# A change to a kernel

A Trainium2 kernel in raw Bass. Each change is traced through the code before it is run; then its result is given, and at the end why.

## The inputs

From the reference program:

~~~python
D_MODEL = 1024
BATCH = 1
SEQ = 512
DEPTH = 1
EPS = 1e-6
A_HEAD_DIM = 64
A_HEADS_PER_GROUP = 4
A_GROUPS = ((128, 1), (512, 4), (2048, 16))
A_HEADS = A_HEADS_PER_GROUP * len(A_GROUPS)
A_WIDTH = A_HEADS * A_HEAD_DIM
A_OUT = A_HEADS_PER_GROUP * A_HEAD_DIM
A_ROT_DIM = A_HEAD_DIM // 4
A_ROPE_THETA = 500000.0
B_HEADS = 8
B_NOPE = 64
B_ROPE = 32
B_QK = B_NOPE + B_ROPE
B_V = 64
B_Q_RANK = 512
B_KV_RANK = 256
B_ROPE_THETA = 10000.0
B_BLOCK = 128
B_OUT = B_HEADS * B_V
D_FF = 4 * D_MODEL
IN_A = 3 * A_WIDTH
IN_B = B_Q_RANK + B_KV_RANK + B_ROPE
IN_G = 2 * D_MODEL
IN_TOTAL = IN_A + IN_B + IN_G
CHUNK = 64
Q_BLOCK = 128
NEG_BIG = -1e30
EXP_CLIP = 60.0
D_MIX = D_MODEL
N_MIXERS = 4
GROUP_W = D_MIX // N_MIXERS
S5_CH = 16
S5_GROUPS = GROUP_W // S5_CH
S5_STATE = 64
S5_DT_MIN = 1e-3
S5_DT_MAX = 1e-1
HG_HEADS = 4
HG_DH = GROUP_W // HG_HEADS
FOX_HEADS = 4
FOX_DH = GROUP_W // FOX_HEADS
ML_HEADS = 4
ML_DH = GROUP_W // ML_HEADS
ML_CONV = 4
F32 = jnp.float32
def setup_inputs(seed=0):
    out = dict(first_inputs(seed))
    for name, value in second_inputs(seed + 1).items():
        if name != "x":
            out[name + "_2"] = value
    return out
def setup_inputs(seed=0):
    import zlib
    import numpy as np
    out = dict(_drawn_inputs(seed))
    spreads = {}
    factors = {'b_gate': 7.981,
     's5_lambda_re_2': 64.0,
     's5_c_re_2': 2.726,
     'mix_gain_2': 5.301,
     'ln_mix_pre_2': 3.481,
     'ln_mix_post_2': 4.694,
     'ln_ffn_pre_2': 4.369,
     'ln_ffn_post_2': 22.994,
     's5_b_re_2': 2.791,
     's5_b_im_2': 2.947,
     's5_c_im_2': 5.696}
    for name, (base, spread) in spreads.items():
        noise = np.random.default_rng([zlib.crc32(name.encode()), seed]).standard_normal(out[name].shape)
        drawn = base * np.exp(spread * noise) if base else spread * noise
        out[name] = jnp.asarray(drawn.astype(out[name].dtype))
    for name, factor in factors.items():
        out[name] = (out[name] * factor).astype(out[name].dtype)
    return out
~~~

## The kernel

This version passes the check below. Parts that the changes do not touch are left out, as marked.

~~~python
from contextlib import ExitStack
import numpy as np
import concourse.bass as bass
from concourse import mybir
ALU = mybir.AluOpType
ACT = mybir.ActivationFunctionType
AX = mybir.AxisListType
F32 = mybir.dt.float32
BF16 = mybir.dt.bfloat16
F32R = mybir.dt.float32r
P = 128
S = 512
T = S // P
D = 1024
KD = D // P
EPS = 1e-6
KB = 1024
DH = 64
# ... lines 19 to 21 left out
B_HEADS = 8
B_QK = 96
# ... lines 24 to 42 left out
    def __init__(self, sem):
        self.sem = sem
        self.base = 0
# ... lines 46 to 48 left out
    def __init__(self, hi, lo):
        self.hi, self.lo = hi, lo
# ... lines 51 to 83 left out
    def sig(name):
        if name not in k.sems:
            k.sems[name] = Signal(ctx.enter_context(nc.semaphore(name)))
        return k.sems[name]
    k.sig = sig
# ... lines 89 to 100 left out
    def __init__(self, src, at=0, per=1, row=0):
        self.src, self.at, self.per, self.row = src, at, per, row
class Weights:
    def __init__(self, pieces, before):
        self.pieces = pieces
        self.n = sum(p.src.shape[1] if p.per == 1 else p.per * p.src.shape[2] for p in pieces)
        self.landed = before + 16 * len(pieces)
def add_weights(k, *pieces):
    g = len(k.chunks)
    before = k.chunks[g - SLOTS].landed if g >= SLOTS else 0
    k.chunks.append(Weights(pieces, before))
def columns_of(d, name, chunks, per, width, a, b, beside=None):
# ... lines 113 to 194 left out
    def __init__(self, eng, signal):
        self.eng, self.s = eng, signal
# ... lines 197 to 201 left out
    def __init__(self, k, at):
        self.k = k
        self.gain = k.sb("op_gain", at[0], [P, D])
        self.xn = k.sb("op_xn", at[1], [P, 2, D])
        self.junk = k.sb("op_junk", at[2], [P, D])
        self.poles_act, self.poles_dve = s5_poles(k)
        self.ms, self.rs, self.half = k.stat[:, 0:2 * T], k.stat[:, 2 * T:3 * T], k.stat[:, 3 * T:3 * T + 1]
        (self.cols_in, self.ident_in, self.spread, self.gained, self.sumsq, self.mean, self.root, self.scaled, self.turned,
         self.high, self.low, self.low_pool) = (k.sig("op_" + n) for n in (
             "cols", "ident", "spread", "gained", "sumsq", "mean", "root", "scaled", "turned", "high", "low", "low_pool"))
    def banks(self, t):
        return [self.k.pb[4 + t % 2 * 2 + c] for c in range(2)]
    def sync(self, sp):
        k, d = self.k, self.k.d
        for t in range(T):
            sp.dma_start(k.h[:, t, :], d["x"][t * P:(t + 1) * P, :]).then_inc(k.x_in[t].sem, 16)
        issue_chunks(k, sp, SLOTS)
        consts = ((k.identb[:, :], "identb"), (k.mask_band[:, :], "mask_band"),
                  (k.mask_d4[:, :], "mask_d4"), (k.mask_d16[:, :], "mask_d16"),
                  (k.mask_row[:, :], "mask_row"), (k.mask_col[:, :], "mask_col"),
                  (k.mask_lev[:, :, :], "mask_lev"), (k.ropeA[:, :, :, :], "ropeA"),
                  (k.ropeB[:, :, :], "ropeB"))
        for dst, name in consts:
            sp.dma_start(dst, d[name]).then_inc(k.c_in.sem, 16)
        sp.wait_ge(k.c_in.sem, 16 * len(consts))
# ... lines 227 to 338 left out
        k.sig(n) for n in ("norm_sumsq", "norm_root", "norm_scaled", "norm_turned", "norm_evac_act", "norm_evac_dve"))
# ... lines 340 to 401 left out
def stage_gemm(k, steps, evac, owner=None, act_each=None, dve_each=None, dve_tail=None, pool=None,
               needs=(), closing=None, opening=None, begun=0, sync=None, ahead=LEAD, pe_tail=None):
    nc = k.nc
    done, free_act, free_dve = (k.sig(n) for n in ("gemm_done", "gemm_free_act", "gemm_free_dve"))
# ... lines 406 to 409 left out
    end = chunks[-1] + 1
# ... lines 411 to 512 left out
    free_act.base, free_dve.base = a, v
# ... lines 514 to 520 left out
    def __init__(self, k, steps, evac, rounds):
        self.k, self.steps, self.evac, self.rounds, self.steps_on_pe = k, steps, evac, rounds, rounds
        self.done, self.free = k.sig("beside_done"), k.sig("beside_free")
        note_freed(k, steps, self.done)
        self.first, self.end = steps[0][0], steps[-1][0] + 1
        self.units = [(i, u) for i in range(len(steps)) for u in range(2)]
# ... lines 527 to 530 left out
    def sync(self, sp):
        issue_chunks(self.k, sp, self.end + SLOTS)
# ... lines 533 to 567 left out
class LatentNorms:
    def __init__(self, k, qc, kvc, kb_junk):
        self.k = k
        self.parts = [(qc[:, :, :], 512, k.stat[:, 0:T], k.stat[:, T:2 * T]),
                      (kvc[:, :, :], 256, k.stat[:, 2 * T:3 * T], k.stat[:, 3 * T:4 * T])]
        self.half = k.stat[:, 4 * T:5 * T]
        self.junk = k.sb("norm_junk", kb_junk, [P, 512])
        self.sq, self.mean, self.root = (k.sig("norm_" + n) for n in ("sumsq", "mean", "root"))
# ... lines 576 to 598 left out
class GatesAndTurns:
    early = True
    def __init__(self, k, steps, evac, turns, order, rounds):
        self.k, self.steps, self.evac, self.turns, self.order, self.rounds = k, steps, evac, turns, order, rounds
        self.steps_on_pe = max(rounds) + 1
        self.done, self.free = k.sig("beside_done"), k.sig("beside_free")
        self.turned, self.high, self.low = (k.sig("norm_" + n) for n in ("turned", "evac_act", "evac_dve"))
        note_freed(k, steps, self.done)
        self.first, self.end = steps[0][0], steps[-1][0] + 1
        self.place = {x: n for n, x in enumerate(order)}
    def bank(self, x):
        return self.k.pb[6 + self.place[x] % 2]
# ... lines 611 to 617 stand in the diff
    def pool(self, pool):
        pass
    def unit(self, pe, kind, n, half):
        k, x = self.k, (kind, n)
# ... lines 622 to 647 left out
    def keep(self, act, r):
        for kind, n, half in self.rounds.get(r, ()):
            if kind == "turn":
                _, f, dst, gain = self.turns[n]
                act.wait_ge(self.turned.sem, self.turned.base + n + 1)
                self.k.nc.scalar.mul(dst.hi[:, f, :], self.bank((kind, n))[:, :], gain).then_inc(self.high.sem, 1)
# ... lines 654 to 656 left out
        for kind, n, half in self.rounds.get(r, ()):
# ... lines 658 to 666 left out
        for kind, n, half in self.rounds.get(r, ()):
            if kind == "gate" and half and (n % 2 or n == 14):
                split(self.k, eng, min(self.steps[n][0] + 1 + LEAD, self.end + LEAD))
    def next_tiles(self, pe, exps):
        pe.wait_ge(*exps)
        pe.wait_ge(self.low.sem, self.low.base + 4)
        wait_chunk(self.k, pe, self.up[0][0])
        for _, _, out, pairs, first, last in self.up:
            products(self.k, out, pairs, first, last).then_inc(self.k.sig("gemm_done").sem, 1)
# ... lines 676 to 680 left out
def stage_attention(k, batches, scale, bufs_kb, sums_kept=False, beside=None, paired=False):
    nc = k.nc
    nb = len(batches)
    scored, negmax, expd, turned, ev_act, ev_dve, mixed, out_free = (
        k.sig(n) for n in ("att_scored", "att_negmax", "att_exp", "att_turned", "att_ptT_act", "att_ptT_dve",
                           "att_mixed", "att_out"))
# ... lines 687 to 689 left out
    ns = max(len(b["segs"]) for b in batches)
    mx = k.sb(f"mx{k.att_n}", bufs_kb + 8, [P, nb, ns])
    nm = k.sb(f"nm{k.att_n}", bufs_kb + 8.5, [P, nb, ns])
# ... lines 693 to 704 stand in the diff
            def scores(i):
                b = batches[i]
                if i >= 2:
                    pe.wait_ge(expd.sem, expd.base + i - 1)
                for (c0, c1), parts in zip(b["segs"], b["scores"]):
                    for m, (a, r, lo, hi, *row) in enumerate(parts):
# ... lines 711 to 714 left out
            def scores_of_pair(i):
                if i:
                    pe.wait_ge(expd.sem, expd.base + i)
# ... lines 718 to 727 left out
            def turn(i):
                b = batches[i]
                pe.wait_ge(expd.sem, expd.base + i + 1)
# ... lines 731 to 736 left out
            def mix(i):
# ... lines 738 to 740 left out
                if i >= 2:
                    pe.wait_ge(out_free.sem, out_free.base + i - 1)
# ... lines 743 to 762 left out
            if paired and beside.early:
                beside.next_tiles(pe, (expd.sem, expd.base + nb))
# ... lines 765 to 785 left out
        def _(act):
            def exponentials(i):
# ... lines 788 to 795 left out
                e.then_inc(expd.sem, 1)
            for i in range(0, nb + 1, 2) if paired and beside.early else ():
                beside.keep(act, i - 2)
                beside.keep(act, i - 1)
                if i < nb:
                    exponentials(i)
# ... lines 802 to 807 stand in the diff
                if i < nb:
# ... lines 809 to 811 left out
                if i < nb:
# ... lines 813 to 827 left out
        def _(dve):
# ... lines 829 to 840 left out
            def normalise(j):
                b = batches[j]
                m = len(b["segs"])
                dve.wait_ge(expd.sem, expd.base + j + 1)
                link(nc.vector.reciprocal(li[:, j, 0:m], ls[:, j, 0:m]))
                dve.wait_ge(mixed.sem, mixed.base + j + 1)
                if m == 1:
                    nc.vector.tensor_scalar(b["out"], k.pb[4 + j % 2][:, 0:DH], li[:, j, 0:1], None,
                                            ALU.mult).then_inc(out_free.sem, 1)
                else:
                    nc.vector.tensor_tensor(
                        b["out"], k.pb[4 + j % 2][:, 0:m * DH].rearrange("p (m e) -> p m e", m=m),
                        li[:, j, 0:m].unsqueeze(2).to_broadcast([P, m, DH]), ALU.mult).then_inc(out_free.sem, 1)
            for i in range(0, nb + 2, 2) if paired else ():
                if beside.early:
                    beside.lows(dve, i - 2)
                    beside.lows(dve, i - 1)
                if i < nb:
                    maximum(i)
                    maximum(i + 1)
# ... lines 861 to 866 stand in the diff
                        beside.dve(dve, i + 1)
# ... lines 868 to 870 left out
                if i < nb:
# ... lines 872 to 891 left out
def latent_scores(k, qT, kT, n):
    t, h = n // 2 % T, 2 * (n // (2 * T)) + n % 2
    k.nc.tensor.matmul(k.pb[4 + n % 4][:, :], qT[0:B_QK, h, t * P:(t + 1) * P], kT[0:B_QK, h, :],
                       start=True, stop=True).then_inc(k.sig("att_scored").sem, 1)
def stage_latent_attention(k, qT, kT, v, oT, sync, after):
    nc = k.nc
    nb, steps, scale = T * B_HEADS, T * B_HEADS // 2, B_QK ** -0.5
    probs = k.sb("mla_probs", 185, [P, 4, S])
    probsT = k.sb("mla_probsT", 195, [P, 4, S])
    mx, nm, ls, li = (k.sb("mla_" + n, 193 + i / 4, [P, nb]) for i, n in enumerate(("max", "negmax", "sum", "inverse")))
    scored, negmax, expd, scaled, turned, copied, mixed, high, low = (
# ... lines 903 to 905 left out
    with nc.Block() as block:
# ... lines 907 to 910 left out
        def _(pe):
# ... lines 912 to 917 stand in the diff
                if n >= 2:
# ... lines 919 to 923 left out
            def mix(s):
# ... lines 925 to 947 left out
                products(k, out, pairs, True, True).then_inc(k.sig("gemm_done").sem, 1)
        @block.scalar
        def _(act):
            def exponential(n):
# ... lines 952 to 954 left out
                nc.scalar.activation(probs[:, n % 4, :], SCORES[n % 4][:, :], ACT.Exp, bias=nm[:, n:n + 1], scale=scale,
                                     accum_out=ls[:, n:n + 1]).then_inc(expd.sem, 1)
# ... lines 957 to 1017 left out
def stage_turn(k, items, before=None, sync=None, norms=None, gates=None, begun=0, pe_tail=None):
# ... lines 1019 to 1083 left out
    ev_act.base, ev_dve.base = a, v
# ... lines 1085 to 1094 left out
    def __init__(self, k, tag, g, lhs, phases, gain_name, at, pre=None, part=None, needs=None, out=None, aside=None,
                 ahead=None, lead=None):
        self.k, self.first, self.lhs, self.phases, self.pre = k, g, lhs, phases, pre
        self.end = g + 2 * len(phases)
        self.lead = lead
        self.part, self.needs, self.out, self.aside = part, needs or {}, out, aside
        self.ahead, self.ahead_done = ahead or ((), None)
# ... lines 1102 to 1129 left out
    def sync(self, sp, after=None):
# ... lines 1131 to 1327 left out
        def add(t):
            dve.wait_ge(self.root.sem, self.root.base + per * t + 1)
            for c in range(2):
                h = k.h[:, t, self.cols(c)]
                dve.wait_ge(self.scaled.sem, self.scaled.base + 2 * t + c + 1)
                v.scalar_tensor_tensor(out=h, in0=self.z[:, self.cols(c)], scalar=self.rs[:, t:t + 1], in1=h,
                                       op0=ALU.mult, op1=ALU.add).then_inc(self.added.sem, 1)
# ... lines 1335 to 1413 left out
def gemm(k, g, kt, per, tiles, j, banks=range(8)):
    steps = []
    for k0 in range(0, kt, per):
        k1 = min(k0 + per, kt)
        for n, (m, cols, lhs, rhs, (c0, width, row)) in enumerate(tiles):
            pairs = []
            for f in range(k0, k1):
                w = slot(k, g, (f - k0) * row + c0, (f - k0) * row + c0 + width)
                pairs.append((lhs(f) if lhs else w, rhs(f) if rhs else w))
            steps.append((g, j + n, k.pb[banks[(j + n) % len(banks)]][0:m, 0:cols], pairs, k0 == 0, k1 == kt))
        g += 1
    return steps, j + len(tiles), g
# ... lines 1426 to 1431 left out
def first_block(k):
# ... lines 1433 to 1438 left out
    kpe = k.sb("kpe", 152, [P, T, 32])
    kpT = k.sb("kpT", 185, [32, S])
    gates = k.sb("gates", 152.5, [P, 16, S])
    steps, dst, j = [], [], 0
# ... lines 1443 to 1459 left out
    stage_gemm(k, steps, evac_a, opening=opening, act_each=opening.poles("act"), dve_each=opening.poles("dve"), ahead=1)
# ... lines 1461 to 1465 left out
    items = [([qk[:, g_, t, f * P:(f + 1) * P] for t in range(T)], P, qk[:, g_, :, f * P:(f + 1) * P], None, T if g_ else 0)
# ... lines 1467 to 1474 left out
    steps, j = [], 0
# ... lines 1476 to 1485 left out
    rounds = {0: (2,), 2: (3, 4), 4: (5,), 6: (6, 7), 8: (8,)}
    rounds = {r: [("gate", n, half) for n in ns for half in range(2)] for r, ns in rounds.items()}
    rounds.update({10 + 2 * n: [("gate", 9 + n, 0), ("gate", 9 + n, 1)] + ([("turn", n, 0)] if n < 6 else [])
                   for n in range(7)})
    beside = GatesAndTurns(k, steps, evac_gates, turns, order, rounds)
    norms = LatentNorms(k, qc, kvc, 195)
    stage_turn(k, items, rope_a, sync=beside.sync_begun, norms=norms, gates=beside)
    norms.close()
    oA = k.sb("oA", 195, [P, 3, T, 260])
    batches = []
    for grp, pair, t in [(grp, pair, None) for grp in (1, 2) for pair in range(2)] + [
            (0, pair, t) for pair in range(2) for t in range(T)]:
        for h in (2 * pair, 2 * pair + 1):
# ... lines 1499 to 1508 left out
            else:
# ... lines 1510 to 1512 left out
                batches.append(dict(
                    segs=[(0, w)],
                    scores=[[(q[:, t, :], kk[:, a:b, :], 0, w),
                             (k.identb[:, :], k.mask_band[:, m0:m0 + w], 0, w)]],
# ... lines 1517 to 1526 stand in the diff
        s, j, g = gemm(k, g, 4, 4, uq, j)
        steps += s
    s, j, g = gemm(k, g, 2, 2, token_tiles(lambda perm, f, t: kvcT[:, f, t * P:(t + 1) * P],
# ... lines 1530 to 1533 left out
    def evac_b(who, eng, j, ps):
        t, half = j % 4, (j // 4) % 2
        if j < 8:
            return scaled(who, qB[:, t, half * 4:half * 4 + 4, :].rearrange("p h e -> p (h e)"), ps, norms.root_of(0, t))
# ... lines 1538 to 1544 stand in the diff
    def turn_outputs(pe, release):
        pe.wait_ge(mix.ready.sem, mix.ready.base + 5)
        for f, (srcs, *_) in enumerate(items[0:2]):
# ... lines 1548 to 1554 stand in the diff
    k.gain_rows = k.d["scratch"][0].rearrange("s n -> (s n)")[0:3 * D].rearrange("(i n) -> i n", i=3)
    def keep_rows(sp):
        sp.dma_start(k.gain_rows.rearrange("i (f e) -> (i f) e", e=P), rows[:, 0:P]).then_inc(k.rows_kept.sem, 16)
        sp.wait_ge(k.rows_kept.sem, 16)
    qTb = k.sb("qTb", 104, [P, 8, S])
    kTb = k.sb("kTb", 120, [P, 8, S])
    items.append(([k.cols[:, pre:pre + 24]] * T, 24, rows[:, :], None))
# ... lines 1562 to 1568 stand in the diff
    mixT = k.split("mixT", 16, [P, KD, S], 32)
    ga, gb = k.sb("gated_a", 185, [P, KD, S]), k.sb("gated_b", 104, [P, 2, S])
    steps, j = [], 0
    s, j, g = gemm(k, g, 2, 2, feature_tiles(mixAT, range(0, D, P), D), j)
# ... lines 1573 to 1577 left out
    free, summed, high, ended = k.sig("gemm_free_dve"), k.sig("gated_sum"), k.sig("gated_high"), k.sig("gated_low")
# ... lines 1579 to 1589 left out
    def add(pool):
        for f in range(KD):
            pool.wait_ge(free.sem, free.base + KD + f + 1)
            nc.gpsimd.tensor_tensor(ga[:, f, :], ga[:, f, :], gb[:, f % 2, :], ALU.add).then_inc(summed.sem, 1)
    def split_sum(act, j):
        if j < 2 * KD:
            nc.scalar.activation(gates[:, j, :], gates[:, j, :], ACT.Sigmoid).then_inc(gate_made.sem, 1)
# ... lines 1597 to 1600 left out
    def last_low(dve):
        low(dve, KD - 2)
        low(dve, KD - 1).then_inc(ended.sem, 1)
    k.s5_in = S5Inputs(k)
    begun, _, _ = gemm(k, g + 4, KD, 8, feature_tiles(k.xT, (0, P), 2 * P), 0)
    closing = Closing(k, "mix1", g, lambda f, t: mixT[:, f, t * P:(t + 1) * P], FULL_DEPTH, "norm_mix_post",
                      (108, 112, 116, 128, 120), pre=0, aside=k.s5_in, ahead=(begun, k.sig("gemm_done")),
                      needs={(0, 0): (free.sem, free.base + KD + 6), (1, 0): (ended.sem, ended.base + 1)})
    stage_gemm(k, steps, gated, lambda j: "dve", act_each=split_sum, dve_tail=last_low, pool=add, closing=closing,
               begun=len(after[0:3]))
# ... lines 1611 to 1620 left out
    steps, j, needs, tile = [], 0, {}, []
    for part in range(MLP1_PARTS):
# ... lines 1623 to 1631 left out
        tile += [("up", part, f) for f in range(H)]
# ... lines 1633 to 1641 left out
    up = [i for i, x in enumerate(tile) if x[0] == "up"]
    taken = k.sig("gemm_free_dve").base
    begun2, _, _ = gemm(k, g + 4, KD, 8, feature_tiles(k.xT, (0, P), 2 * P), 0, range(4))
    closing = Closing(k, "mlp1", g, lambda f, t: hid[:, f, t * P:(t + 1) * P], FULL_DEPTH, "norm_mlp_post",
                      (152, 120, 124, 156, 104), pre=1, part=y, ahead=(begun2, k.sig("proj2_done")),
                      needs={(0, 0): (k.sig("gemm_free_dve").sem, taken + up[-5] + 1),
                             (1, 0): (k.sig("gemm_free_dve").sem, taken + up[-1] + 1)})
    def evac_ff(who, eng, j, ps):
        kind, part, f = tile[j]
# ... lines 1651 to 1662 left out
    stage_gemm(k, steps, evac_ff, lambda j: "both" if tile[j][0] == "up" else "dve", needs=needs,
               pool=s5_powers(k, er, ei, 166), closing=closing, begun=len(begun))
    k.g = closing.end
    k.s5_powers = er, ei
# ... lines 1667 to 1675 stand in the diff
        self.oc, self.t2 = k.sb("oc", 185, [P, T, 256]), k.sb("combtmp", 189, [P, T, 256])
        self.w3, self.mxw, self.sumw = (k.sb("w3", 193, [P, 3, T, 4]), k.sb("mxw", 193.25, [P, T, 4]),
                                        k.sb("sumw", 193.5, [P, T, 4]))
# ... lines 1679 to 1702 stand in the diff
            v.tensor_tensor(oA[:, 0, :, 256 + 2 * pair:258 + 2 * pair], a, b, ALU.subtract).then_inc(self.ready.sem, 1)
    def rope_key(self, dve):
        link, kpe = Chain(dve, self.k.sig("dve_chain")), self.kpe
        cos, sin = self.k.ropeB[:, :, 0:16], self.k.ropeB[:, :, 16:32]
        link(rotate(self.k, dve, kpe[:, :, 0:16], kpe[:, :, 16:32], cos, sin, [self.tmpk[:, i] for i in range(4)]))
        link(self.k.nc.vector.tensor_copy(self.kB[:, :, :, DH:96], kpe[:, :, :].unsqueeze(2).to_broadcast([P, T, 8, 32])))
    def weights(self, dve):
        v = self.k.nc.vector
        link = Chain(dve, self.k.sig("dve_chain"))
        dve.wait_ge(self.back.sem, 32)
        ls = [s[:, :, 256:260] for s in self.sources()]
        link(v.tensor_tensor(self.mxw[:, :, :], ls[0], ls[1], ALU.max))
        link(v.tensor_tensor(self.mxw[:, :, :], self.mxw[:, :, :], ls[2], ALU.max))
        for i in range(3):
            v.tensor_tensor(self.w3[:, i], ls[i], self.mxw[:, :, :], ALU.subtract).then_inc(self.done.sem, 1)
# ... lines 1718 to 1728 left out
    def add(self, dve, i):
        v, oc, t2 = self.k.nc.vector, self.oc, self.t2
        link = Chain(dve, self.k.sig("dve_chain"))
        dst = (oc if i == 0 else t2)[:, :, :].rearrange("p t (h e) -> p t h e", h=4)
        link(v.tensor_tensor(dst, self.sources()[i][:, :, 0:256].rearrange("p t (h e) -> p t h e", h=4),
                             self.w3[:, i].unsqueeze(3).to_broadcast([P, T, 4, DH]), ALU.mult))
        if i == 1:
            link(v.tensor_tensor(oc[:, :, :], oc[:, :, :], t2[:, :, :], ALU.add))
        elif i == 2:
            v.tensor_tensor(oc[:, :, :], oc[:, :, :], t2[:, :, :], ALU.add).then_inc(self.ready.sem, 1)
            dve.wait_ge(self.ready.sem, self.ready.base + 5)
# ... lines 1740 to 1773 stand in the diff
    fm = k.sb("fm", 104, [P, 14, S])
# ... lines 1775 to 1787 left out
    end = stage_recurrent(k, side)
    begun, _, _ = gemm(k, g + 4, KD, 8, feature_tiles(k.xT, (0, P), 2 * P), 0)
    closing = Closing(k, "mix2", g, end.operand, FULL_DEPTH, "ln_mix_post_2", (176, 142, 150, 180, 196), pre=2, lead=end,
                      ahead=(begun, k.sig("gemm_done")))
# ... lines 1792 to 1796 left out
    steps, j, needs, tile, n = [], 0, {}, [], 0
    for part, tiles in enumerate(FF2_PARTS):
# ... lines 1799 to 1816 left out
    def evac_glu(who, eng, j, ps):
        kind, n, f = tile[j]
# ... lines 1819 to 1832 left out
        if j < len(tile) and tile[j][0] == "up":
# ... lines 1834 to 1836 left out
        if j and tile[j - 1][0] == "up":
# ... lines 1838 to 1896 left out
    def __init__(self, k):
        self.k = k
        self.br, self.bi = k.sb("s5_b_re", 166, [P, 8, 32]), k.sb("s5_b_im", 167, [P, 8, 32])
        self.bb = k.sb("s5_bb", 168, [P, 2, 8, 32])
        self.bt = k.sb("s5_bt", 170, [P, 2, 8, 32])
        self.bT = k.sb("s5_bT", 160, [P, 2, 2, P])
        self.cT = k.sb("s5_cT", 162, [P, 3, 8, 32])
        self.p_in, self.scaled, self.turned = (k.sig(n) for n in ("s5_in", "s5_scaled", "s5_turned"))
# ... lines 1905 to 1968 left out
def stage_proj2(k, g):
# ... lines 1970 to 1979 left out
    done, copied = k.sig("proj2_done"), k.sig("proj2_copied")
    steps, j, first = [], 0, g
# ... lines 1982 to 1992 left out
    n_tiles, end = j, g
# ... lines 1994 to 1999 left out
    gates = k.hg_gates
# ... lines 2001 to 2021 left out
    with nc.Block() as block:
# ... lines 2023 to 2028 left out
        def _(pe):
            def inject(*units):
                if units[0] == 0:
                    pe.wait_ge(copied.sem, copied.base + 2)
                else:
                    pe.wait_ge(taken.sem, taken.base + units[0])
                for c in range(2):
                    for n in units:
                        q = 32 * (n % 4)
                        mm = nc.tensor.matmul(BU[n][c][:, :], bT[q:q + 32, c, n // 4, :], uT[q:q + 32, n // 4, :],
                                              start=True, stop=True, tile_position=(q, 0))
                        if c == 1:
                            mm.then_inc(bu.sem, 1)
# ... lines 2042 to 2052 left out
            for i, (c, j, out, pairs, start, last) in enumerate(steps):
                if i < 2:
# ... lines 2055 to 2060 stand in the diff
                    project(4, 5)
                if c not in seen:
                    seen.add(c)
                    n = c - first - 2
                    if n == 3:
# ... lines 2066 to 2072 stand in the diff
                    wait_chunk(k, pe, c)
                if start and held[j] is not None:
                    pe.wait_ge(copied.sem, copied.base + held[j] + 1)
                elif start and j >= j_tm:
# ... lines 2077 to 2084 left out
        def _(act):
            split_hi(k, act, first + LEAD)
            for j in range(n_tiles):
# ... lines 2088 to 2099 left out
                if j == n_tiles - 3:
                    act.wait_ge(prod.sem, prod.base + 7)
                    gates.parts(act)
                if j == n_tiles - 2:
# ... lines 2104 to 2110 stand in the diff
            link = Chain(dve, k.sig("dve_chain"))
            def unit(n):
# ... lines 2113 to 2146 left out
                                   op0=ALU.mult, op1=ALU.add)
# ... lines 2148 to 2154 stand in the diff
                    link(v.scalar_tensor_tensor(out=cv[:, f, i:], in0=x[:, 0:S - i],
# ... lines 2156 to 2182 left out
class GateRows:
    def __init__(self, k):
# ... lines 2185 to 2194 left out
        self.parts = [k.sb(f"rows_split{i}", kb, [P, 2, S], F32R) for i, kb in enumerate((156, 112, 108))]
        self.moved, self.ones, self.split = k.sig("rows_moved"), k.sig("rows_ones"), k.sig("rows_parts")
        self.low, self.log, self.made, self.turned = (k.sig("rows_" + n) for n in ("low", "log", "made", "turned"))
    def sync(self, sp):
        k = self.k
        sp.wait_ge(self.split.sem, self.split.base + 3)
        sp.wait_ge(self.ones.sem, self.ones.base + 3)
        for dst, row, i in ((k.f_left, 0, 0), (k.f_right, 2, 1), (k.m_row, 0, 2)):
            for p in range(2):
                sp.dma_start(plain(dst[row + p::32, :]), plain(self.parts[i][0:4, p, :])).then_inc(self.moved.sem, 16)
# ... lines 2205 to 2210 left out
    def logs(self, act):
        k, e = self.k, self.e
        act.wait_ge(self.low.sem, self.low.base + 1)
        k.nc.scalar.activation(e[0:4, :, :], e[0:4, :, :], ACT.Exp).then_inc(self.log.sem, 1)
        act.wait_ge(self.log.sem, self.log.base + 1)
        k.nc.scalar.activation(e[0:4, :, :], e[0:4, :, :], ACT.Ln, bias=1.0).then_inc(self.log.sem, 1)
    def small(self, dve):
        k, v, e, m = self.k, self.k.nc.vector, self.e[0:4, :, :], self.mn[0:4, :, :]
        link = Chain(dve, k.sig("dve_chain"))
        z = k.grow[0:4, 0::2, :]
        v.memset(self.zero[0:4, :], 0.0)
        v.tensor_scalar(m, z, 0.0, None, ALU.min)
        v.scalar_tensor_tensor(out=e, in0=z, scalar=-1.0, in1=z, op0=ALU.mult, op1=ALU.min).then_inc(self.low.sem, 1)
# ... lines 2224 to 2241 left out
        for part, (row, sign) in zip(self.parts, self.sources()):
# ... lines 2243 to 2246 left out
        for part, (row, sign) in zip(self.parts, self.sources()):
# ... lines 2248 to 2274 left out
class HgrnGates:
# ... lines 2276 to 2279 left out
        self.part, self.X = (k.sb("hg_gate_" + n, at, [P, 4, 256])[:, :, :] for n, at in (("part", 172), ("x", 124)))
# ... lines 2281 to 2287 left out
        self.low, self.log, self.neg, self.exp, self.weighed, self.log2, self.sigm, self.ready = (
            k.sig("hg_gate_" + n) for n in ("low", "log", "neg", "exp", "weighed", "log2", "sigmoid", "ready"))
# ... lines 2290 to 2293 left out
    def negative(self, dve):
        dve.wait_ge(self.low.sem, self.low.base + 1)
        self.k.nc.vector.tensor_scalar(self.X, self.z, -1.0, 60.0, ALU.mult, ALU.min).then_inc(self.neg.sem, 1)
    def bound_ends(self, dve):
        k, v, lbt = self.k, self.k.nc.vector, self.lbt
        link = Chain(dve, k.sig("dve_chain"))
        dve.wait_ge(self.lb_exp.sem, self.lb_exp.base + 1)
        link(v.reciprocal(lbt[:, 1, :], lbt[:, 0, :]))
        link(v.tensor_tensor(lbt[:, 1, :], lbt[:, 1, :], lbt[:, 0, :], ALU.mult))
        link(v.tensor_tensor(lbt[:, 2, :], lbt[:, 1, :], lbt[:, 1, :], ALU.subtract))
        link(v.tensor_scalar(lbt[:, 2, :], lbt[:, 2, :], 0.0, None, ALU.max))
        v.tensor_scalar(lbt[:, 3, :], lbt[:, 2, :], -1.0, 1.0, ALU.mult, ALU.add).then_inc(self.lb.sem, 1)
    def pool(self, pool, converted, root_of_squares):
        k, g, z, X, kk = self.k, self.k.nc.gpsimd, self.z, self.X, self.kk
# ... lines 2308 to 2310 left out
        pool.wait_ge(self.log.sem, self.log.base + 4)
        g.tensor_tensor(self.part, self.part, X, ALU.add).then_inc(self.low.sem, 1)
# ... lines 2313 to 2325 left out
        x.then_inc(self.ready.sem, 1)
        root_of_squares(pool)
    def parts(self, act):
        self.k.nc.scalar.activation(self.part, self.z, ACT.Relu, scale=-1.0).then_inc(self.log.sem, 1)
    def magnitudes(self, act):
        a = self.k.nc.scalar
# ... lines 2332 to 2341 stand in the diff
        act.wait_ge(self.neg.sem, self.neg.base + 1)
        self.k.nc.scalar.activation(self.X, self.X, ACT.Exp).then_inc(self.exp.sem, 1)
    def logs2(self, act):
        act.wait_ge(self.weighed.sem, self.weighed.base + 1)
        self.k.nc.scalar.activation(self.X, self.X, ACT.Ln, bias=1.0).then_inc(self.log2.sem, 1)
    def sigmoid(self, act):
        self.k.nc.scalar.activation(self.kk[:, :, :], self.k.fm[:, 4:6, :], ACT.Sigmoid,
                                    scale=-1.0).then_inc(self.sigm.sem, 1)
    def sums(self, dve):
        dve.wait_ge(self.ready.sem, self.ready.base + 1)
# ... lines 2352 to 2359 left out
class FoxSide:
    early = False
    def __init__(self, k, g):
# ... lines 2363 to 2377 left out
        self.done, self.free = k.sig("side_done"), k.sig("side_free")
        self.given, self.cubed, self.sigmoid, self.gelu, self.high, self.low, self.gated = (
            k.sig("s5_" + n) for n in ("y", "cubed", "sigmoid", "gelu", "gelu_high", "gelu_low", "gated"))
        self.summed, self.conv_sigmoid = k.sig("conv_summed"), k.sig("conv_sigmoid")
        self.hg = k.hg_gates
        self.order = (("tm", 0), ("tm", 1), ("glu", 0), ("glu", 1), ("tm", 2), ("tm", 3), ("gm", 0), ("gm", 1))
        self.at = {x: n for n, x in enumerate(self.order)}
        self.rounds = {1: (("tm", 0, 0, 2), ("tm", 0, 1, 2)), 2: (("tm", 1, 0, 2),), 3: (("tm", 1, 1, 2),),
                       4: (("glu", 0, 0, 2), ("glu", 0, 1, 2)), 5: (("glu", 1, 0, 2), ("glu", 1, 1, 2)),
                       6: (("tm", 2, 0, 2),), 7: (("tm", 2, 1, 2),), 8: (("tm", 3, 0, 2), ("tm", 3, 1, 2)),
                       9: (("gm", 0, 0, 4),), 10: (("stat", 0, 0, 1), ("gm", 0, 1, 4)), 11: (("gm", 0, 2, 4),),
                       12: (("spread", 0, 0, 1), ("gm", 0, 3, 4)), 14: (("gm", 1, 0, 4), ("gm", 1, 1, 4)),
                       15: (("gm", 1, 2, 4),), 16: (("gm", 1, 3, 4),)}
# ... lines 2391 to 2394 left out
    def sync(self, sp):
        issue_chunks(self.k, sp, self.g + 3 + SLOTS)
# ... lines 2397 to 2410 left out
    def pe(self, pe, r):
        k, g = self.k, self.g
        for kind, i, part, parts in self.rounds.get(r, ()):
# ... lines 2414 to 2444 left out
            else:
                wait_chunk(k, pe, g if kind == "tm" else g + 2)
                w = KD // parts
                mm = products(k, self.bank(n)[:, 0:256] if kind == "tm" else self.bank(n)[:, :],
                              self.pairs[kind, i][w * part:w * part + w], part == 0, part == parts - 1)
            if part == parts - 1:
                mm.then_inc(self.done.sem, 1)
    def act(self, act, r):
# ... lines 2453 to 2459 stand in the diff
            ps = self.bank(n)
            act.wait_ge(self.done.sem, self.done.base + n + 1)
            if kind == "tm":
                x = a.copy(k.tm[:, 0, i, :], ps[:, 0:256])
            elif kind == "glu":
# ... lines 2465 to 2468 left out
        if r == 1:
            act.wait_ge(self.cubed.sem, self.cubed.base + 1)
            a.activation(self.t1[:, :, :], self.t1[:, :, :], ACT.Sigmoid,
                         scale=2.0 * float(np.sqrt(2.0 / np.pi))).then_inc(self.sigmoid.sem, 1)
        elif r == 2:
            act.wait_ge(self.gelu.sem, self.gelu.base + 1)
# ... lines 2475 to 2485 stand in the diff
            act.wait_ge(self.gated.sem, self.gated.base + 1)
# ... lines 2487 to 2489 left out
        elif r == 11:
# ... lines 2491 to 2494 left out
    def dve(self, dve, r):
# ... lines 2496 to 2505 left out
        elif r == 2:
            dve.wait_ge(self.sigmoid.sem, self.sigmoid.base + 1)
            v.tensor_tensor(self.gT[:, :, :], yS[:, :, :], t1[:, :, :], ALU.mult).then_inc(self.gelu.sem, 1)
        elif r == 3:
# ... lines 2510 to 2524 stand in the diff
                link(v.scalar_tensor_tensor(out=cv[:, f, i:], in0=x[:, 0:S - i],
# ... lines 2526 to 2557 left out
def stage_fox(k, g):
    batches = []
# ... lines 2560 to 2572 left out
    stage_attention(k, batches, 1.0, 158, beside=side, paired=True)
# ... lines 2574 to 2578 left out
    hg = side.hg
    b, kk = hg.b, hg.kk
    end = MixerEnd(k, acc_of=116)
    X = k.sb("hg_x", 32, [P, 2, 2, S])
# ... lines 2583 to 2595 left out
    nl, steps = len(halves), 2 * T
# ... lines 2597 to 2738 left out
            def logs(n):
                h, u = step_of(n)
                c0 = u * P
                if n:
                    pe.wait_ge(dec.sem, dec.base + n)
                nc.tensor.matmul(LOGS[:, c0:S], k.f_right[32 * h:32 * h + 2, 0:P], k.m_row[32 * h:32 * h + 2, c0:S],
                                 start=True, stop=False, tile_position=(32 * h, 0), skip_group_check=True)
                nc.tensor.matmul(LOGS[:, c0:c0 + P], k.identb[:, :], k.mask_col[:, :], start=False,
                                 stop=True, skip_group_check=True).then_inc(dm.sem, 1)
# ... lines 2748 to 3047 left out
    parts = {"mix_pre": columns(x["norm_mix_pre"]), "b_gate": columns(x["b_gate"]),
             "q_norm": columns(x["mla_q_norm"]), "kv_norm": columns(x["mla_kv_norm"]),
             "mlp_pre": columns(x["norm_mlp_pre"]), "mix_pre2": lb("ln_mix_pre_2"),
             "ffn_pre2": lb("ln_ffn_pre_2"), "mix_gain2": lb("mix_gain_2"),
             "hg_lb": lb("hgrn_lb_logits_2"),
             "conv_w": np.ascontiguousarray(x["mlstm_conv_w_2"][0].reshape(4, 4, P).transpose(2, 1, 0).reshape(P, 16)),
# ... lines 3054 to 3109 left out
~~~

## The check

Each version is built for the chip and then run in the instruction-level simulator with its race detector on. The run must end, and the outputs must be finite and agree with the reference within bounds. A version can fail by a data race, a semaphore race, a deadlock, NaN or inf, wrong values, a read of memory that it has not written, or a refusal by the build. The simulator fills memory that was never written with NaN and refuses most reads of bytes that still belong to an earlier tile.

## Change 1, to the kernel above

~~~diff
--- before.py
+++ after.py
@@ -611,7 +611,13 @@
     def released(self, x):
         kind, n = x
         return (self.free.sem, self.free.base + n + 1) if kind == "gate" else (self.low.sem, self.low.base + n + 1)
-    def sync(self, sp):
+    def sync(self, sp, normalised):
+        issue_chunks(self.k, sp, self.end)
+        sp.wait_ge(*normalised)
+        self.combine.send(sp)
+        issue_chunks(self.k, sp, self.end + 2)
+        sp.wait_ge(self.done.sem, self.done.base + len(self.steps))
+        self.combine.fetch(sp)
         issue_chunks(self.k, sp, self.end + SLOTS)
     def sync_begun(self, sp):
         issue_chunks(self.k, sp, self.first + 1 + SLOTS)
@@ -693,12 +699,17 @@
     ls = k.sb(f"ls{k.att_n}", bufs_kb + 9, [P, nb, ns])
     li = k.sb(f"li{k.att_n}", bufs_kb + 9.5, [P, nb, ns])
     chain = k.sig("dve_chain")
+    combine = beside.combine if beside is not None and beside.early else None
+    if combine is not None:
+        combine.mx, combine.nm, combine.ls = mx, nm, ls
     def width(b):
         return b["segs"][-1][1]
     with nc.Block() as block:
         @block.sync
         def _(sp):
-            if beside is not None:
+            if beside is not None and beside.early:
+                beside.sync(sp, (out_free.sem, out_free.base + 8))
+            elif beside is not None:
                 beside.sync(sp)
         @block.tensor
         def _(pe):
@@ -802,6 +813,12 @@
                     exponentials(i + 1)
                 beside.splits(split_hi, act, i - 2)
                 beside.splits(split_hi, act, i - 1)
+                if i == 12:
+                    act.wait_ge(expd.sem, expd.base + 8)
+                    combine.logs(act, 0, 8)
+                elif i == nb - 2:
+                    act.wait_ge(expd.sem, expd.base + nb)
+                    combine.logs(act, 8, nb)
                 if i < nb:
                     evac("act", act, i)
             for i in range(0, nb + 1, 2) if paired and not beside.early else ():
@@ -861,6 +878,10 @@
                 if beside.early:
                     beside.splits(split_lo, dve, i - 2)
                     beside.splits(split_lo, dve, i - 1)
+                    if i == 14:
+                        combine.group_sums(dve)
+                    elif i == nb:
+                        combine.pair_sums(dve)
                 else:
                     beside.dve(dve, i)
                     if i < nb:
@@ -912,6 +933,7 @@
             def scores(n):
                 if n >= 4:
                     pe.wait_ge(expd.sem, expd.base + n - 3)
+                if n:
                     latent_scores(k, qT, kT, n)
             def turn(n):
                 pe.wait_ge(scaled.sem, scaled.base + n + 1)
@@ -1517,10 +1539,11 @@
                     values=[[v[:, grp, u, h * DH:(h + 1) * DH] for u in range(a, b)]],
                     out=oA[:, grp, t, h * DH:(h + 1) * DH]))
     uq = token_tiles(lambda perm, f, t: qcT[:, f, t * P:(t + 1) * P], [(0, 384, 0)], 384)
-    beside.up = gemm(k, g, 4, 4, uq, 0)[0][0:2]
-    shares = stage_attention(k, batches, DH ** -0.5, 185, True, beside, paired=True)
+    beside.up = gemm(k, g, 4, 4, uq, 0)[0][0:1]
     qB = k.sb("qB", 24.25, [P, T, 8, 96])
     kB = k.sb("kB", 140, [P, T, 8, 96])
+    mix = beside.combine = Combine(k, oA, qB, kB, kpe)
+    stage_attention(k, batches, DH ** -0.5, 185, True, beside, paired=True)
     vB = k.sb("vB", 36.25, [P, T, 8, DH])
     steps, dst, j = [], [], 0
     for _ in range(2):
@@ -1538,7 +1561,6 @@
         kv = ps.rearrange("p (h e) -> p h e", h=4)
         scaled(who, kB[:, t, half * 4:half * 4 + 4, 0:DH], kv[:, :, 0:DH], norms.root_of(1, t))
         return scaled(who, vB[:, t, half * 4:half * 4 + 4, :], kv[:, :, DH:], norms.root_of(1, t))
-    mix = Combine(k, oA, shares, qB, kB, kpe)
     mixAT = k.split("mixAT", 16, [P, 2, S], 20)
     pre = COLS["mlp_pre"][0]
     items = [([mix.oc[:, t, f * P:(f + 1) * P] for t in range(T)], P, mixAT[:, f, :], None) for f in range(2)]
@@ -1548,7 +1570,7 @@
             pe.wait_ge(*release[8 + f])
             turn_tokens(k, f, srcs, P).then_inc(k.sig("turn_done").sem, 1)
     stage_gemm(k, steps, evac_b, lambda j: "dve" if j % 2 and j < 8 else "act", act_each=mix.act, dve_each=mix.dve,
-               sync=mix.sync, ahead=1, begun=2, pe_tail=turn_outputs)
+               ahead=1, begun=1, pe_tail=turn_outputs)
     mix.close()
     rows = k.sb("pre_gains", 44.25, [24, S])
     k.rows_kept = k.sig("rows_kept")
@@ -1562,7 +1584,7 @@
     for h in range(B_HEADS):
         items.append(([qB[:, t, h, :] for t in range(T)], 96, qTb[0:96, h, :], None))
         items.append(([kB[:, t, h, :] for t in range(T)], 96, kTb[0:96, h, :], None))
-    stage_turn(k, items, begun=2, pe_tail=lambda pe: [latent_scores(k, qTb, kTb, n) for n in range(4)])
+    stage_turn(k, items, begun=2, pe_tail=lambda pe: latent_scores(k, qTb, kTb, 0))
     oBT = k.split("oBT", 136, [P, 4, S], 144)
     after, _, _ = gemm(k, g, 2, 2, feature_tiles(mixAT, range(0, D, P), D), 0)
     stage_latent_attention(k, qTb, kTb, vB, oBT, keep_rows, after[0:3])
@@ -1667,9 +1689,8 @@
     return None
 W_OA = 260
 class Combine:
-    def __init__(self, k, oA, shares, qB, kB, kpe):
+    def __init__(self, k, oA, qB, kB, kpe):
         self.k, self.oA, self.qB, self.kB, self.kpe = k, oA, qB, kB, kpe
-        self.mx, self.nm, self.ls = shares
         self.logged, self.ready = k.sig("act_chain"), k.sig("combine_ready")
         self.sent, self.back, self.done, self.exp = (k.sig("combine_" + n) for n in ("sent", "back", "done", "exp"))
         self.nat = k.sb("natA", 16, [P, 2, T, W_OA])
@@ -1679,24 +1700,31 @@
         self.tmpq, self.tmpk = k.sb("ropetmpq", 195, [P, 4, T, 8, 16]), k.sb("ropetmpk", 46.5, [P, 4, T, 16])
         self.evac_act = k.sig("gemm_free_act")
         self.evac_base = self.evac_act.base
-    def sync(self, sp):
+        self.evac_dve = k.sig("gemm_free_dve")
+        self.evac_dve_base = self.evac_dve.base
+    def send(self, sp):
         d, oA = self.k.d, self.oA
-        sp.wait_ge(self.ready.sem, self.ready.base + 4)
+        sp.wait_ge(self.ready.sem, self.ready.base + 2)
         for t in range(T):
             for i in range(2):
                 sp.dma_start(d["scratch"][i, t::T, :], oA[:, 1 + i, t, :]).then_inc(self.sent.sem, 16)
+    def fetch(self, sp):
         sp.wait_ge(self.sent.sem, 16 * 2 * T)
         for i in range(2):
-            sp.dma_start(self.nat[:, i, :, :], d["scratch"][i].rearrange("(t p) n -> p t n", p=P)).then_inc(self.back.sem, 16)
-    def logs(self, act):
-        self.k.nc.scalar.activation(self.mx[:, :, :], self.ls[:, :, :], ACT.Ln).then_inc(self.logged.sem, 1)
-    def log_sums(self, dve):
+            sp.dma_start(self.nat[:, i, :, :],
+                         self.k.d["scratch"][i].rearrange("(t p) n -> p t n", p=P)).then_inc(self.back.sem, 16)
+    def logs(self, act, a, b):
+        self.k.nc.scalar.activation(self.mx[:, a:b, :], self.ls[:, a:b, :], ACT.Ln).then_inc(self.logged.sem, 1)
+    def group_sums(self, dve):
         v, oA = self.k.nc.vector, self.oA
         dve.wait_ge(self.logged.sem, self.logged.base + 1)
         for grp in (1, 2):
             at = slice(4 * grp - 4, 4 * grp)
             v.tensor_tensor(oA[:, grp, :, 256:260].rearrange("p t h -> p h t"), self.mx[:, at, :], self.nm[:, at, :],
                             ALU.subtract).then_inc(self.ready.sem, 1)
+    def pair_sums(self, dve):
+        v, oA = self.k.nc.vector, self.oA
+        dve.wait_ge(self.logged.sem, self.logged.base + 2)
         for pair in range(2):
             at = slice(8 + 8 * pair, 16 + 8 * pair)
             a, b = (x[:, at, 0].rearrange("p (t h) -> p t h", h=2) for x in (self.mx, self.nm))
@@ -1740,34 +1768,31 @@
     def rope_query(self, dve):
         k, qB = self.k, self.qB
         dve.wait_ge(self.evac_act.sem, self.evac_base + 4)
+        dve.wait_ge(self.evac_dve.sem, self.evac_dve_base + 4)
         cos, sin = k.ropeB[:, :, 0:16], k.ropeB[:, :, 16:32]
         Chain(dve, k.sig("dve_chain"))(rotate(
             k, dve, qB[:, :, :, 64:80], qB[:, :, :, 80:96], cos.unsqueeze(2).to_broadcast([P, T, 8, 16]),
             sin.unsqueeze(2).to_broadcast([P, T, 8, 16]), [self.tmpq[:, i] for i in range(4)]))
     def act(self, act, j):
-        if j == 0:
-            self.logs(act)
-        if j == 6:
+        if j == 4:
             act.wait_ge(self.done.sem, self.done.base + 3)
             self.k.nc.scalar.activation(self.w3[:, :, :, :], self.w3[:, :, :, :], ACT.Exp).then_inc(self.exp.sem, 1)
     def dve(self, dve, j):
         if j == 0:
-            self.log_sums(dve)
-        elif j == 1:
             self.rope_key(dve)
-        elif j == 5:
+        elif j == 2:
             self.weights(dve)
-        elif j == 6:
+        elif j == 4:
             self.sums(dve)
             self.add(dve, 0)
-        elif j in (7, 8):
-            self.add(dve, j - 6)
-        elif j == 10:
+        elif j in (5, 6):
+            self.add(dve, j - 4)
+        elif j == 8:
             self.rope_query(dve)
     def close(self):
         self.done.base += 3
         self.exp.base += 1
-        self.logged.base += 1
+        self.logged.base += 2
         self.ready.base += 5
 def second_block(k, out):
     nc, g = k.nc, k.g
@@ -2055,6 +2080,8 @@
                     continue
                 if i == 10:
                     rows.read(pe)
+                if i == 12:
+                    inject(4, 5)
                 if i in (10, 14):
                     project(i // 2 - 5, i // 2 - 4)
                 if i == j_tm + 6:
@@ -2066,7 +2093,7 @@
                         rows.turn(pe)
                     if n == 8:
                         project(6)
-                    if n in (0, 2, 4):
+                    if n in (0, 2):
                         inject(n, n + 1)
                     if n in (6, 7):
                         inject(n)
@@ -2104,7 +2131,7 @@
                     act.wait_ge(summed.sem, summed.base + 2)
                     gates.magnitudes(act)
             split_hi(k, act, end + LEAD)
-            gates.logs(act)
+            gates.small(act)
         @block.vector
         def _(dve):
             v = nc.vector
@@ -2148,7 +2175,7 @@
             dve.wait_ge(prod.sem, prod.base + 5)
             dve.wait_ge(copied.sem, copied.base + PROJ2_TILES.index(13) + 1)
             cv = k.conv
-            for f in range(3):
+            for f in range(2):
                 x = fm[:, 10 + f, :]
                 link(v.tensor_scalar(cv[:, f, :], x, col(k, "conv_w", 4 * f + 3), None, ALU.mult))
                 for i in (1, 2):
@@ -2332,10 +2359,11 @@
         a.activation(self.X, self.z, ACT.Abs).then_inc(self.log.sem, 1)
         act.wait_ge(self.lb_in.sem, self.lb_in.base + 1)
         a.activation(self.lbt[:, 0, :], self.lbt[:, 0, :], ACT.Exp).then_inc(self.lb_exp.sem, 1)
+    def small(self, act):
+        act.wait_ge(self.log.sem, self.log.base + 2)
+        self.k.nc.scalar.activation(self.X, self.X, ACT.Exp, scale=-1.0).then_inc(self.log.sem, 1)
     def logs(self, act):
         a = self.k.nc.scalar
-        act.wait_ge(self.log.sem, self.log.base + 2)
-        a.activation(self.X, self.X, ACT.Exp, scale=-1.0).then_inc(self.log.sem, 1)
         act.wait_ge(self.log.sem, self.log.base + 3)
         a.activation(self.X, self.X, ACT.Ln, bias=1.0).then_inc(self.log.sem, 1)
     def exponential(self, act):
@@ -2453,7 +2481,9 @@
         k, a = self.k, self.k.nc.scalar
         if r == 0:
             split_hi(k, act, self.g + 2)
-        for kind, i, part, parts in self.rounds.get(r - 1, ()):
+            self.hg.logs(act)
+        ended = self.rounds.get(r - 1, ()) + self.rounds.get(r, ()) if r % 2 else ()
+        for kind, i, part, parts in ended:
             if part < parts - 1 or kind in ("stat", "spread"):
                 continue
             n = self.at[(kind, i)]
@@ -2475,11 +2505,12 @@
             a.copy(self.gs.hi[:, :, :], self.gT[:, :, :]).then_inc(self.high.sem, 1)
         elif r == 4:
             split_hi(k, act, self.g + 3)
+        elif r == 5:
+            self.hg.sigmoid(act)
+        elif r == 6:
             self.hg.exponential(act)
-        elif r == 6:
-            self.hg.sigmoid(act)
+        elif r == 8:
             self.hg.logs2(act)
-        elif r == 8:
             act.wait_ge(self.gated.sem, self.gated.base + 1)
             a.activation(self.sq[:, :, :], self.sg[:, :, :], ACT.Square).then_inc(self.squared.sem, 1)
         elif r == 10:
@@ -2510,15 +2541,16 @@
             dve.wait_ge(self.high.sem, self.high.base + 1)
             v.tensor_tensor(self.gs.lo[:, :, :], self.gT[:, :, :], plain(self.gs.hi[:, :, :]),
                             ALU.subtract).then_inc(self.low.sem, 1)
-            self.hg.bound_ends(dve)
-            self.hg.negative(dve)
         elif r == 5:
             split_lo(k, dve, self.g + 3)
         elif r == 7:
             dve.wait_ge(self.free.sem, self.free.base + self.at[("glu", 1)] + 1)
             v.tensor_tensor(self.sg[:, :, :], self.sg[:, :, :], self.gT[:, :, :], ALU.mult).then_inc(self.gated.sem, 1)
-        elif r == 4:
-            f = 3
+        if r == 4:
+            self.hg.bound_ends(dve)
+            self.hg.negative(dve)
+        elif r in (6, 8):
+            f = r // 2 - 1
             x = k.fm[:, 10 + f, :]
             link(v.tensor_scalar(cv[:, f, :], x, col(k, "conv_w", 4 * f + 3), None, ALU.mult))
             for i in (1, 2):
~~~

### Trace

1. The hunks in order.
   - `GatesAndTurns.sync` takes `normalised`, sends and fetches the combine data, and splits its chunk issue in three.
   - `stage_attention` hands `mx`, `nm`, `ls` to `combine` and passes `out_free.base + 8`.
   - ACT gets `combine.logs` at i = 12 and nb-2; DVE gets `group_sums` at 14 and `pair_sums` at nb.
   - Latent `scores` issues for n > 0; `pe_tail` issues only n = 0.
   - `beside.up` shrinks to one tile, with `begun=1`.
   - `Combine` is built before attention, and `sync=mix.sync` goes.
   - `Combine` methods are split, indices shift, and `logged.base` grows by 2.
   - proj2 moves `inject(4, 5)` to i == 12, replaces `gates.logs` by `gates.small`, and runs conv f in range(2).
   - FoxSide evacuates on odd rounds only, shifts the hg calls, and takes f = 2, 3 at r = 6, 8.

2. SP in attention. Batches: (grp 1, 2) x 2 pairs x 2 heads = 8, then 2 x 4 x 2 = 16, so nb = 24. `out_free.base + 8` covers batches 0 to 7, exactly groups 1 and 2. `send` also waits `self.ready.base + 2`, the two increments of `group_sums`. Both the columns 0:256 and 256:260 of `oA[:, 1 + i]` are therefore written before the DMA reads them. `fetch` waits 16·2·4 = 128, which is the full count of eight DMAs; the Trainium skill's DMA page says only the full count means all data landed. Closed.

3. Does `fetch` overwrite live bytes? `natA` is [P, 2, 4, 260] fp32, 8320 bytes from 16 KiB to 24.125 KiB. The write is new inside attention. It is preceded by `sp.wait_ge(self.done.sem, self.done.base + len(self.steps))`, so every gate product has completed. The declaration of the gates' operand is left out; `mixT` at 16 and 32 and `vB`, `rows`, `tmpk` up to 47.5 all fit a 32 KiB gate operand there. Whether any attention operand also sits there cannot be seen. The printed wait is the right kind; the address remains a risk.

4. Can SP hold up a chunk that others need? SP issues to `self.end`, waits, sends, issues to `end + 2`, waits for all gates, fetches. Gate tiles appear to be two per chunk, from `(n % 2 or n == 14)`. After gate 13 (round 18) a split reaches end-1+LEAD, and after gate 14 (round 20) end+LEAD. Gate 15 is in round 22. With LEAD = 2 the last split needs chunks below end+2, which are issued before the wait on all gates. LEAD's value is left out; FoxSide's `split_hi(k, act, self.g + 2)` after proj2's `end + LEAD` suggests at most 2. The earlier wait needs `group_sums` at DVE i = 14, before any round-18 split at i = 20. `next_tiles` needs chunk end only. No cycle shows.

5. ACT logs. At i = 12 exponentials 0 to 13 are already issued on ACT, and `expd.base + 8` orders 0 to 7, which `logs(act, 0, 8)` reads; at i = 22 exponentials 22 and 23 precede, and the wait is 24. The writes to `mx[:, a:b]` follow the maxima of those batches, since each exponential used their negated maximum. Later maxima go to other rows. `ls[:, 8:nb, :]` has only column 0 visibly written for one-segment batches; the old `logs` read the same full span, and `pair_sums` takes column 0 only. The line that fills the rest is left out, and it must precede the read even now that the read moves into the block.

6. DVE sums. `group_sums` waits `logged.base + 1`, `pair_sums` `+ 2`; the two Ln instructions run in order on ACT, and `close` adds 2. `ready` rises 2, then 4, then 5 at `add(2)`, matching `turn_outputs` and `close`. `w3` at 193 and `sumw` at 193.5 overlay `mx` and `nm`, but are written in `weights` and `sums`, after `group_sums` and `pair_sums`. The removed SP wait on `ready + 4` also guarded `oA[:, 0, :, 256:]`; its only reader, `weights`, is on DVE in the later block, and the passing code already relies on the block boundary for `oA`'s outputs. Settled.

7. The following gemm. DVE: `rope_key` at 0, `weights` at 2, `sums` at 4, adds at 5 and 6, `rope_query` at 8. ACT's Exp at j = 4 waits `done + 3`, given by `weights`. `rope_query` needs query tiles 0 to 7: ACT holds 0, 2, 4, 6 and DVE 1, 3, 5, 7, so both waits of +4 are exact, and at j = 8 DVE has issued tile 7. `evac_base` is read before attention; attention's gates use `beside_free`, so the base stays. `tmpq` at 195 overlays `oA`, whose last reader is `add(0)` and whose DMA reads ended at `sent`. `begun=1` agrees with one `up` product.

8. Latent scores. Formerly n < 4 did nothing inside `scores`, as the guard on both lines shows; `if n:` now issues 1 to 3, and `pe_tail` issues 0 into bank 4. Would `scores(1)` be called? The guard would be pointless otherwise; the caller is left out. Each n is scored once if so.

9. proj2. `inject(4, 5)` waits `taken.base + 4`, which needs units 0 to 3 injected. `begun2` shows two 128-column tiles in the first chunk; n = 2 begins at i = 7 and i = 12 lies at n = 4. The injections of 0 to 3 precede it. Essentially the same position as before.

10. The hg chain. Increments of `log`: Relu 1, Abs 2, `small` 3, `logs` 4. `small` waits 2 and `logs` waits 3, now at FoxSide r = 0. The pool waits 4; could it sit in proj2 and hang? It leads to `weighed` and `ready`, after `low` feeds `negative` and `exponential`, which already ran in FoxSide, and it takes `root_of_squares` there; so it belongs to the Fox block. `negative` at DVE r = 4, `exponential` at 6, `logs2` at 8 keep their semaphore order.

11. FoxSide evacuation. Ends: tm0 r1, tm1 r3, glu0 r4, glu1 r5, tm2 r7, tm3 r8, gm0 r13 evacuation, gm1 r17. Each is evacuated no later than before, so bank reuse holds: tm2 starts at 6 and needs glu0, freed at 5. ACT at odd r now waits on PE's round r, where it formerly waited on r-1; PE's loop order is left out, but nothing printed puts round r behind that evacuation.

12. Convolution. f = 0, 1 in proj2 and 2, 3 at r = 6, 8 cover four; formerly 0 to 2 and 3. If each body increments `conv_summed` once, the total stays 4. The increment and the wait for that total are left out. Any hidden `elif r == 6` or `8` would be shadowed, and none is seen.

13. Weighing. No printed line gives a failure. The riskiest access is the fetch into `natA`, closed by the wait on `done.base + len(self.steps)`; next come the odd-round wait and the conv count. A pass is forecast, with a race as the likeliest alternative.

Verdict before the run: it passes the check (chance of passing: 66 in 100).

### Result

The version passed the check. It also gave the right result on a Trainium2 chip.

## Why change 1 passed

A near version failed with a data race:

~~~text
RaceCondition: Single-core race (core 0)
READ(qB_1330) without proper synchronization with prior op WRITE(qB_1330) which is DVE instruction #251, but this READ is only synchronized with DVE instructions through #250.
Prior Instruction I-2909 : DVE TensorScalarPtr wait:S[gemm_done]>=33 out=[dt.float32@qB_1330_set+2688:[[3072, 128], [1, 384]]] in=[dt.float32@bank7_set:[[512, 128], [1, 384]], dt.float32@stat_69_set+7:[[64, 128], [1, 1]]] op0=AluOpType.mult reverse0=False op1=AluOpType.bypass reverse1=False apply_transpose=False is_tensor_scalar_addr=False is_scalar_tensor_tensor=False is_tensor_tensor_scan=False negate_second_output=False  update:S[gemm_free_dve]++1
[cut]
~~~

From that version to this one:

~~~diff
--- before.py
+++ after.py
@@ -1701,4 +1701,6 @@
         self.evac_act = k.sig("gemm_free_act")
         self.evac_base = self.evac_act.base
+        self.evac_dve = k.sig("gemm_free_dve")
+        self.evac_dve_base = self.evac_dve.base
     def send(self, sp):
         d, oA = self.k.d, self.oA
@@ -1767,4 +1769,5 @@
         k, qB = self.k, self.qB
         dve.wait_ge(self.evac_act.sem, self.evac_base + 4)
+        dve.wait_ge(self.evac_dve.sem, self.evac_dve_base + 4)
         cos, sin = k.ropeB[:, :, 0:16], k.ropeB[:, :, 16:32]
         Chain(dve, k.sig("dve_chain"))(rotate(
~~~

The easiest place to break was `rope_query`, moved from j == 10 to j == 8. It reads and rewrites `qB[:, :, :, 64:96]`, and the DVE itself evacuates query tiles 1, 3, 5 and 7 into `qB`. Tile 7 has t = 3 and half = 1, so it starts at 3·768 + 384 = 2688. That is the near message's `qB_1330_set+2688`, a DVE write that ends in `gemm_free_dve`++1. Its read was ordered only through DVE #250, and the write was #251. The message does not print the reader; `rope_query` is likely.

The earlier kernel had no such wait. There `add(2)` ran at j == 8, after tile 7, and ended in `dve.wait_ge(self.ready.sem, self.ready.base + 5)`; a later DVE completion covered tile 7. Now `add(2)` runs at j == 6, before tile 7, so that cover is gone. The new `dve.wait_ge(self.evac_dve.sem, self.evac_dve_base + 4)` counts tiles 1, 3, 5, 7 exactly, and the ACT wait of +4 counts 0, 2, 4, 6.

The rule comes from the message and from the Trainium skill's VectorE page: a read after a write on VectorE is not made safe by program order; here the semaphore wait orders it. How the near version behaves on a chip was not run.

The trace in hindsight. The forecast was right. Step 7 decided it: it counted both +4 waits and matched them to the odd and even tiles, though it did not say that moving `add(2)` from j == 8 to j == 6 is what made the DVE wait necessary, and step 13 ranked the `natA` fetch above it. Steps 3, 4, 5, 8, 9, 10, 11 and 12 leaned on left-out lines: the gate operand's address, LEAD, the rest of `ls`, the caller of `scores`, the tiles per chunk, the pool order, the PE loop and bank map, and the `conv_summed` count. The pass settles these doubts for the simulator, and the correct chip result agrees.

To carry over. When work is moved earlier on VectorE, check whether an unrelated wait that sat between a write and its read on that engine has moved ahead of the write, and count the wait that replaces it.
